# A change to a kernel

A Trainium2 kernel in raw Bass. Each change is traced through the code before it is run; then its result is given, and at the end why.

## The inputs

From the reference program:

~~~python
D_MODEL = 1024
BATCH = 1
SEQ = 512
DEPTH = 1
DEC_BATCH = 8
DEC_SEQ = 8
PAST_LEN = 4096
PAGE_SIZE = 128
D_LRU = D_MODEL // 2
D_RET = D_MODEL - D_LRU
N_LRU_BLOCKS = 8
LRU_BLOCK = D_LRU // N_LRU_BLOCKS
CONV_W = 4
LRU_C = 8.0
N_RET_HEADS = 4
RET_DK = D_RET // N_RET_HEADS
RET_DV = D_RET // N_RET_HEADS
D_QK = N_RET_HEADS * RET_DK
RET_CHUNK = 128
ROPE_BASE = 10000.0
D_IN_PROJ = 2 * D_LRU + 2 * D_QK + 2 * D_RET
SPLITS = (D_LRU, 2 * D_LRU, 2 * D_LRU + D_QK, 2 * D_LRU + 2 * D_QK, 2 * D_LRU + 2 * D_QK + D_RET)
N_EXPERT_GROUPS = 4
EXPERTS_PER_GROUP = 4
N_EXPERTS = N_EXPERT_GROUPS * EXPERTS_PER_GROUP
TOP_K_IN_GROUP = 2
D_EXPERT = 256
NORM_EPS = 1e-6
GN_EPS = 1e-5
kernel_name = 'hymba_rglru_retention_hmoe_step'
F32 = jnp.float32
~~~

The reference program's inputs, by name, type and shape:

~~~text
x_prompt: float32 [1, 512, 1024]
x_sample: float32 [8, 8, 1024]
state_conv: float32 [1, 8, 3, 512]
state_lru: float32 [1, 8, 512]
state_ret: float32 [1, 8, 4, 128, 128]
c_prompt: float32 [1, 1024]
c_sample: float32 [8, 1024]
w_mod: float32 [1, 1024, 6144]
b_mod: float32 [1, 6144]
norm_pre_mix: float32 [1, 1024]
norm_post_mix: float32 [1, 1024]
norm_pre_ffn: float32 [1, 1024]
norm_post_ffn: float32 [1, 1024]
w_in: float32 [1, 1024, 3072]
conv_w: float32 [1, 4, 512]
conv_b: float32 [1, 512]
w_rgate: float32 [1, 8, 64, 64]
b_rgate: float32 [1, 8, 64]
w_igate: float32 [1, 8, 64, 64]
b_igate: float32 [1, 8, 64]
lru_lambda: float32 [1, 512]
ret_gn_w: float32 [1, 512]
w_out: float32 [1, 1024, 1024]
w_router_group: float32 [1, 1024, 4]
b_router_group: float32 [1, 4]
w_router_expert: float32 [1, 1024, 16]
b_router_expert: float32 [1, 16]
w_exp_gate: float32 [1, 16, 1024, 256]
w_exp_up: float32 [1, 16, 1024, 256]
w_exp_down: float32 [1, 16, 256, 1024]
~~~

## The kernel

This version passes the check below. Parts that the changes do not touch are left out, as marked.

~~~python
import math
from contextlib import ExitStack
import numpy as np
import concourse.bass as bass
from concourse import mybir
ALU = mybir.AluOpType
# ... lines 7 to 12 stand in the diff
DB, DT = 8, 8
NS = DB * DT
NTOK = SEQ + NS
KT = D // P
DL = 512
MT = DL // P
CONVW = 4
NH = 4
DK = 128
PAST = 4096
NE = 16
NG = 4
EPG = 4
FE = 256
FT = FE // P
NORM_EPS = 1e-6
GN_EPS = 1e-5
TILES = SEQ // P + 1
SROWS = NS
# ... lines 32 to 37 stand in the diff
GAMMA_STEP = [math.exp(DT * g) for g in LOG_G]
C_ID = 0
C_MP = C_ID + P
C_MS = C_MP + P
C_COS = C_MS + NS
C_SIN = C_COS + TILES * 64
C_DQ = C_SIN + TILES * 64
# ... lines 45 to 51 stand in the diff
    c[:, C_ID:C_ID + P] = np.eye(P)
    c[:, C_MP:C_MP + P] = i[:, None] <= i[None, :]
    s = np.arange(NS)
# ... lines 55 to 57 left out
    inv = np.float32(10000.0) ** (-np.arange(half, dtype=np.float32) / np.float32(half))
    for t in range(TILES):
        pos = (t * P + i if t < TILES - 1 else PAST + i % DT).astype(np.float32)
        ang = (pos[:, None] * inv[None, :].astype(np.float32)).astype(np.float32)
        c[:, C_COS + t * 64:C_COS + (t + 1) * 64] = np.cos(ang.astype(np.float64))
        c[:, C_SIN + t * 64:C_SIN + (t + 1) * 64] = np.sin(ang.astype(np.float64))
    for h in range(NH):
        c[:, C_DQ + h] = np.exp((i + 1) * LOG_G[h]) * DK ** -0.5
        c[:, C_DQ + NH + h] = np.exp((i % DT + 1) * LOG_G[h]) * DK ** -0.5
        c[:, C_DK + h] = np.exp(-(i + 1) * LOG_G[h])
        c[:, C_DK + NH + h] = np.exp(-(i % DT + 1) * LOG_G[h])
# ... lines 69 to 77 stand in the diff
    out += [("in", 1, 0), ("in", 1, 1)] + [("mod", 2, k) for k in range(KT)]
    out += [("in", c, h) for c in range(2, 6) for h in range(2)]
    out += [("out", n, h) for n in range(2) for h in range(2)]
    for e in range(NE):
        out += [("wg", e, 0), ("wu", e, 0), ("wd", e, 0)]
    return out
def used_up(piece):
    kind, a, b = piece
    if kind == "mod":
        return {0: 0, 1: 10, 2: 30}[a] + b
    if kind == "in":
# ... lines 89 to 95 stand in the diff
    slot, before, nth = {}, {}, {}
    for p in weight_pieces():
        s = min(range(SLOTS), key=lambda j: held[j][0])
        slot[p], before[p] = s, held[s][1]
        uses[s] += 1
        nth[p] = uses[s]
        held[s] = (used_up(p), p)
    return slot, before, nth
def build(nc, x_prompt, x_sample, state_conv, state_lru, state_ret, c_prompt, c_sample, w_mod, b_mod,
          norm_pre_mix, norm_post_mix, norm_pre_ffn, norm_post_ffn, w_in, conv_w, conv_b, w_rgate,
          b_rgate, w_igate, b_igate, lru_lambda, ret_gn_w, w_out, w_router_group, b_router_group,
          w_router_expert, b_router_expert, w_exp_gate, w_exp_up, w_exp_down, consts,
          y_prompt, y_sample, conv_prompt, lru_prompt, ret_prompt, conv_sample, lru_sample,
# ... lines 109 to 119 stand in the diff
        ring = sb("ring", [P, SLOTS, SLOT])
        hy = sb("hy", [P, MT, NTOK])
        outbT = sb("outbT", [P, NH, NTOK])
        rowsT = sb("rowsT", [P, 416])
        con = sb("con", [P, NCONST])
        modT = sb("modT", [P, 4, 4, 32])
        wgate = sb("wgate", [P, 2, MT, 64])
        gnw = sb("gnw", [P, DL])
        wrt = sb("wrt", [P, KT, NG + NE])
        brt = sb("brt", [P, NG + NE])
        ss = sb("ss", [P, 4, TILES, 2])
        softp = sb("softp", [P, 8, MT])
        gst = sb("gst", [P, NH, 6])
        gmv = sb("gmv", [P, NH, 2])
        grs = sb("grs", [P, NH])
# ... lines 135 to 140 stand in the diff
        arena = sb("arena", [P, 14336])
        def region(at, *dims):
            v = arena[:, at:at + int(np.prod(dims))]
            if len(dims) == 2:
                v = v.rearrange("p (a b) -> p a b", b=dims[1])
            return v
        xn = region(0, TILES, D)
        bm = region(5120, NMOD, 512)
        nm = region(6656, NMOD, 512)
        crow = hy[0:32, 0:2, :].rearrange("p a b -> p (a b)")[:, 0:D]
        par = hy[0:8, 2, 0:DL]
        srow = hy[0:32, 3, 0:DL]
        xr = [region(8192 + i * XRW, XRW) for i in range(2)]
        xc = [region(9408 + i * NTOK, NTOK) for i in range(2)]
        ge = [region(10560 + i * NTOK, NTOK) for i in range(2)]
        R, I, Q = (region(11712 + i * NTOK, NTOK) for i in range(3))
        A = region(13440, NTOK)
        Z = ge[1]
        qs, ks, tB, tS, kr1, vv1, gg1, kr0, vv0, gg0, qr, S, qT, kT, sm, ob = (
            region(i * 512, 512) for i in range(16))
        kr, vv, gg = [kr0, kr1], [vv0, vv1], [gg0, gg1]
        s0 = [region(0, DB, DK), region(1024, DB, DK)]
        vblk = region(2048, DB, DK)
        tab = {n: region(8192 + i * D, D)
               for i, n in enumerate(("g1p", "g1s", "a2p", "a2s", "s2p", "s2s"))}
        tab["g2p"], tab["g2s"] = tab["a2p"], tab["a2s"]
        t1 = region(3072, D)
        u2 = [region(4096, D), region(5120, D)]
        junk = region(6144, D)
        Y = region(0, TILES, D)
# ... lines 171 to 181 stand in the diff
        cT = rowsT[:, 0:256].rearrange("p (k r) -> p k r", r=32)
        parT = rowsT[:, 256:288].rearrange("p (m r) -> p m r", r=8)
# ... lines 184 to 192 left out
        landed = [sem(f"landed{i}") for i in range(SLOTS)]
# ... lines 194 to 248 left out
        s_x1 = sem("s_x1")
        s_xsq = sem("s_xsq")
        s_u2 = sem("s_u2")
        s_u2T = sem("s_u2T")
        s_u2Te = sem("s_u2Te")
        s_rtr = sem("s_rtr")
        s_lg = sem("s_lg")
# ... lines 256 to 261 stand in the diff
        s_hTp = sem("s_hTp")
        s_hTe = sem("s_hTe")
        s_dn = sem("s_dn")
        s_y = sem("s_y")
        s_fsq = sem("s_fsq")
        s_g2 = sem("s_g2")
        s_fin = sem("s_fin")
        s_store = sem("s_store")
# ... lines 270 to 275 stand in the diff
        s_dev = sem("s_dev")
        s_msum = sem("s_msum")
# ... lines 278 to 283 left out
        used = {}
        for p in weight_pieces():
            kind, a, b = p
            if kind == "mod":
                used[p] = (s_mod, KT * a + b + 1)
            elif kind == "in":
                used[p] = (s_xr, MT * (a + 1)) if a < 2 else (s_proj, 4 * (TILES - 1) + a - 1)
# ... lines 291 to 299 stand in the diff
        def spread(eng, parts, done):
            for name, k in parts:
                eng.dma_start(tab[name + "p"], mod_rows_dram[0:1, k * D:(k + 1) * D]
                              .to_broadcast([P, D])).then_inc(done, 16)
                for b in range(DB):
                    eng.dma_start(tab[name + "s"][b * DT:(b + 1) * DT, :],
# ... lines 306 to 314 stand in the diff
                dst = ring[:, slot[p], :]
                if kind == "mod":
                    src = w_mod[0, b * P:(b + 1) * P, a * 2048:(a + 1) * 2048]
                elif kind in ("in", "out"):
                    w = w_in if kind == "in" else w_out
                    src = w[0, b * 4 * P:(b + 1) * 4 * P, a * 512:(a + 1) * 512].rearrange(
                        "(k p) n -> p k n", p=P)
                    dst = dst.rearrange("p (k n) -> p k n", n=512)
                elif kind == "wd":
                    src = w_exp_down[0, a].rearrange("(k p) n -> p k n", p=P)
                    dst = dst.rearrange("p (k n) -> p k n", n=D)
                else:
                    w = w_exp_gate if kind == "wg" else w_exp_up
# ... lines 328 to 333 stand in the diff
            pool.memset(ss[:], 1.0).then_inc(s_zero, 1)
            pool.memset(eps[:, 0:1], NORM_EPS).then_inc(s_zero, 1)
# ... lines 336 to 354 left out
            for j in range(4):
                pool.dma_start(bm[32 * j:32 * j + 32, :, :],
                               b_mod.rearrange("a (g j n) -> a g j n", g=NMOD, j=4)[:, :, j, :]
                               .to_broadcast([32, NMOD, 512])).then_inc(s_bm, 16)
            for gq, j0, w in ((0, 2, norm_pre_mix), (1, 0, norm_post_mix), (2, 0, norm_pre_ffn),
                              (2, 2, norm_post_ffn)):
                for j in range(2):
                    q0 = 32 * (j0 + j)
                    pool.dma_start(nm[q0:q0 + 32, gq, :], w[0:1, j * 512:(j + 1) * 512]
                                   .to_broadcast([32, 512])).then_inc(s_bm, 16)
            for gi, w in enumerate((w_rgate, w_igate)):
                wv = w[0].rearrange("(m a) j k -> a j m k", a=2)
                for a in range(2):
                    pool.dma_start(wgate[64 * a:64 * a + 64, gi, :, :], wv[a]).then_inc(s_wg, 16)
            pool.dma_start(gnw[:], ret_gn_w.to_broadcast([P, DL])).then_inc(s_misc, 16)
# ... lines 370 to 373 left out
            pool.dma_start(brt[:, 0:NG], b_router_group.to_broadcast([P, NG])).then_inc(s_misc, 16)
            pool.dma_start(brt[:, NG:], b_router_expert.to_broadcast([P, NE])).then_inc(s_misc, 16)
# ... lines 376 to 395 left out
            for h in range(NH):
# ... lines 397 to 408 left out
                pool.tensor_tensor(
                    out=vblk[0:NS], in0=vv[0][0:NS, None, h * DK:(h + 1) * DK].to_broadcast([NS, DB, DK]),
                    in1=con[0:NS, C_BM:C_BM + DB].unsqueeze(2).to_broadcast([NS, DB, DK]),
# ... lines 412 to 416 left out
            pool.wait_ge(s_snew, 2 * NH)
            pool.dma_start(ret_sample[0, :, NH - 1].rearrange("b k e -> k b e"),
# ... lines 419 to 424 stand in the diff
        def _(pe):
            def mm(out, lhsT, rhs, first, last):
                return nc.tensor.matmul(out, lhsT, rhs, start=first, stop=last)
            def turn(out, src):
                return nc.tensor.transpose(out, src, ident[0:src.shape[0], 0:src.shape[0]])
# ... lines 430 to 432 left out
            for k in range(KT):
                turn(bank[0][:, 32 * k:32 * k + 32], crow[:, k * P:(k + 1) * P])
            for m in range(MT):
                turn(bank[0][:, 256 + 8 * m:264 + 8 * m], par[:, m * P:(m + 1) * P])
            for m in range(MT):
                last = turn(bank[0][:, 288 + 32 * m:320 + 32 * m], srow[:, m * P:(m + 1) * P])
# ... lines 439 to 614 left out
            for t in range(TILES + 1):
                steps = [lambda: turn_qk(t - 1), lambda: scores(t - 1), lambda: outputs(t - 1),
# ... lines 617 to 626 left out
            def out_proj(t):
# ... lines 628 to 631 left out
                if t >= 2:
                    pe.wait_ge(s_x1, t - 1)
                for c in range(2):
                    for k in range(KT):
                        w = weights(pe, ("out", c, k // 4)).rearrange("p (k n) -> p k n", n=512)
                        src = hy[:, k] if k < MT else outbT[:, k - MT]
# ... lines 638 to 640 left out
            def turn_u2(t):
                n = rows(t)
                pe.wait_ge(s_u2, t + 1)
                if t == 0:
                    pe.wait_ge(s_snew, 2 * NH)
                else:
                    pe.wait_ge(s_u2Te, 2 * t)
                for hf in range(2):
                    for k in range(4):
                        last = turn(bank[4 + hf][:, k * P:k * P + n],
                                    u2[t % 2][0:n, (4 * hf + k) * P:(4 * hf + k + 1) * P])
                    last.then_inc(s_u2T, 1)
                pe.wait_ge(s_u2Te, 2 * t + 2)
# ... lines 654 to 656 left out
                else:
                    pe.wait_ge(s_lg, t)
                for k in range(KT):
                    last = mm(bank[6][0:n, 0:NG + NE], uT[:, k, t * P:t * P + n], wrt[:, k, :],
                              k == 0, k == KT - 1)
                last.then_inc(s_rtr, 1)
            for t in range(TILES + 1):
                if t < TILES:
# ... lines 665 to 712 stand in the diff
                return nc.scalar.activation(out, src, func, **kw).then_inc(done, 1)
            act.dma_start(x[:, 0:TILES - 1, :], x_prompt[0].rearrange("(t p) d -> p t d", p=P))\
# ... lines 715 to 717 left out
            act.dma_start(con[:], consts).then_inc(s_con, 16)
            act.wait_ge(s_c, 32)
            f(crow, crow, ACT.Silu, s_silu)
            act.wait_ge(s_zero, 4)
            act.wait_ge(s_x, 32)
            for t in range(TILES):
                n = rows(t)
# ... lines 725 to 788 left out
            def take(t, c):
                n = rows(t)
                kind = NH * (t == TILES - 1)
                act.wait_ge(s_proj, 4 * t + c + 1)
                if c < 2:
                    dst, col = ((qs, C_DQ), (ks, C_DK))[c]
# ... lines 795 to 850 left out
            def square_x(t):
                n = rows(t)
                act.wait_ge(s_x1, t + 1)
                f(junk[0:n], x[0:n, t], ACT.Square, s_xsq, accum_out=ss[0:n, 2, t, 0:1])
                act.wait_ge(s_xsq, t + 1)
                f(ss[0:n, 2, t, 0:1], ss[0:n, 2, t, 0:1], ACT.Sqrt, s_x1rms, scale=1.0 / D,
                  bias=eps[0:n, 0:1])
            def take_u2T(t):
                n = rows(t)
                for hf in range(2):
                    act.wait_ge(s_u2T, 2 * t + hf + 1)
                    f(uT[:, 4 * hf:4 * hf + 4, t * P:t * P + n],
                      bank[4 + hf][:].rearrange("p (k i) -> p k i", i=P)[:, :, 0:n], ACT.Copy,
                      s_u2Te)
            for t in range(TILES + 1):
# ... lines 866 to 904 stand in the diff
            v = nc.vector
            count = [0]
            def link(ins):
                count[0] += 1
                ins.then_inc(s_vec, 1)
                dve.wait_ge(s_vec, count[0])
# ... lines 911 to 923 left out
            v.tensor_scalar(softp[:, 2], softp[:, 1], 1.0, None, ALU.add).then_inc(s_spin, 1)
# ... lines 925 to 936 left out
            def mod_rows(gq, b):
# ... lines 938 to 942 left out
                dve.wait_ge(s_mod, KT * (gq + 1))
# ... lines 944 to 950 left out
            for k in range(1, KT, 2):
                if k == 7:
                    dve.wait_ge(s_uTp, 8)
                v.tensor_scalar(uT[:, k, 0:SEQ], bank[k % 7 + 1][:],
                                modT[:, k % 4, 2 + k // 4, 0:1], modT[:, k % 4, k // 4, 0:1],
                                ALU.mult, ALU.add).then_inc(s_uTd, 1)
# ... lines 957 to 989 left out
            def rg_lru(m):
# ... lines 991 to 1007 left out
                v.tensor_tensor_scan(hy[:, m], A, I, 0.0, ALU.mult, ALU.add).then_inc(s_lru, 1)
# ... lines 1009 to 1031 left out
            def rotate(t, c):
                n = rows(t)
                src, dst = ((qs, qr), (ks, kr[t % 2]))[c]
# ... lines 1035 to 1053 left out
                v.tensor_tensor(out=halves(dst)[:, :, 1], in0=halves(dst)[:, :, 1],
                                in1=halves(tB)[:, :, 1], op=ALU.add).then_inc(s_rot, 1)
# ... lines 1056 to 1065 left out
            def advance(t):
                dve.wait_ge(s_kv, t + 1)
                dve.wait_ge(s_o, t + 1)
                if t == 0:
                    src = bank[5]
                else:
                    link(v.tensor_tensor(out=tS, in0=S, in1=bank[5][:], op=ALU.add))
                    src = tS
# ... lines 1074 to 1130 left out
            def after_mixer(t):
# ... lines 1132 to 1144 left out
                v.tensor_tensor(out=x[0:n, t], in0=x[0:n, t], in1=t1[0:n], op=ALU.add)\
                    .then_inc(s_x1, 1)
                dve.wait_ge(s_x1rms, t + 1)
# ... lines 1148 to 1153 stand in the diff
                v.tensor_tensor(out=u2[t % 2][0:n], in0=u2[t % 2][0:n],
                                in1=tab["s2" + tag(t)][0:n], op=ALU.add).then_inc(s_u2, 1)
            def take_logits(t):
                n = rows(t)
# ... lines 1158 to 1163 stand in the diff
                if t < TILES:
                    after_mixer(t)
                if t:
                    take_logits(t - 1)
            dve.wait_ge(s_lg, TILES)
            T5 = [P, TILES, NG]
            lg, le = logit[:, :, 0:NG], logit[:, :, NG:]
            rev = con[:, C_REV:C_REV + NG][:, None, :].to_broadcast(T5)
            def tt(out, a, b, op):
                link(v.tensor_tensor(out=out, in0=a, in1=b, op=op))
            def first_max(src, top, onehot):
                link(v.tensor_reduce(out=top, in_=src, axis=AX.X, op=ALU.max))
                tt(onehot, src, top.unsqueeze(2).to_broadcast(T5), ALU.is_equal)
                tt(onehot, onehot, rev, ALU.mult)
# ... lines 1178 to 1183 stand in the diff
                tt(rsel, le.rearrange("p t (g e) -> p t g e", e=EPG)[:, :, :, e], rgrp, ALU.mult)
                link(v.tensor_reduce(out=rin[:, :, e], in_=rsel, axis=AX.X, op=ALU.add))
            first_max(rin, rm1, roh1)
            link(v.tensor_scalar(rsel, roh1, -3.0e38, None, ALU.mult))
            link(v.tensor_scalar(rin2, roh1, -1.0, 1.0, ALU.mult, ALU.add))
            tt(rin2, rin2, rin, ALU.mult)
# ... lines 1190 to 1236 stand in the diff
                link(v.reciprocal(ss[0:n, 3, t, 0:1], ss[0:n, 3, t, 0:1]))
                if t == 0:
                    dve.wait_ge(s_g2, 16 * 9)
                link(v.scalar_tensor_tensor(
                    out=Y[0:n, t], in0=Y[0:n, t], scalar=ss[0:n, 3, t, 0:1],
                    in1=tab["g2" + tag(t)][0:n], op0=ALU.mult, op1=ALU.mult))
                v.tensor_tensor(out=x[0:n, t], in0=x[0:n, t], in1=Y[0:n, t], op=ALU.add)\
                    .then_inc(s_fin, 1)
_INS = ['x_prompt', 'x_sample', 'state_conv', 'state_lru', 'state_ret', 'c_prompt', 'c_sample',
# ... lines 1246 to 1248 left out
        'w_exp_gate', 'w_exp_up', 'w_exp_down']
# ... lines 1250 to 1262 left out
    for i, shape in enumerate(_OUTS):
# ... lines 1264 to 1267 left out
~~~

## The check

Each version is built for the chip and then run in the instruction-level simulator with its race detector on. The run must end, and the outputs must be finite and agree with the reference within bounds. A version can fail by a data race, a semaphore race, a deadlock, NaN or inf, wrong values, a read of memory that it has not written, or a refusal by the build. The simulator fills memory that was never written with NaN and refuses most reads of bytes that still belong to an earlier tile.

## Change 1, to the kernel above

~~~diff
--- before.py
+++ after.py
@@ -7,6 +7,9 @@
 ACT = mybir.ActivationFunctionType
 AX = mybir.AxisListType
 F32 = mybir.dt.float32
+F16 = mybir.dt.float16
+I32 = mybir.dt.int32
+U32 = mybir.dt.uint32
 P = 128
 D = 1024
 SEQ = 512
@@ -32,6 +35,8 @@
 XRW = 3 + SEQ + DB * (3 + DT)
 NMOD = 3
 SLOTS = 9
+CAPACITY = P
+AHEAD = 3
 SLOT = 2048
 LOG_G = [math.log1p(-(2.0 ** (-5.0 - h))) for h in range(NH)]
 GAMMA_CHUNK = [math.exp(P * g) for g in LOG_G]
@@ -45,7 +50,14 @@
 C_DK = C_DQ + 2 * NH
 C_BM = C_DK + 2 * NH
 C_REV = C_BM + DB
-NCONST = C_REV + NG
+C_TRI = C_REV + NG
+C_IOTA = C_TRI + P
+C_TOK = C_IOTA + P
+C_VALID = C_TOK + TILES
+C_BASE = C_VALID + TILES
+NCONST = C_BASE + NE
+def rows(t):
+    return P if t < TILES - 1 else SROWS
 def shape_constants():
     c = np.zeros((P, NCONST), np.float32)
     i = np.arange(P)
@@ -69,9 +81,13 @@
     for b in range(DB):
         c[b * DT:(b + 1) * DT, C_BM + b] = 1.0
     c[:, C_REV:C_REV + NG] = NG - np.arange(NG)
+    c[:, C_TRI:C_TRI + P] = i[:, None] < i[None, :]
+    c[:, C_IOTA:C_IOTA + P] = 1 + i
+    for t in range(TILES):
+        c[:, C_TOK + t] = t * P + i
+        c[:, C_VALID + t] = i < rows(t)
+    c[:, C_BASE:C_BASE + NE] = P * np.arange(NE)
     return c
-def rows(t):
-    return P if t < TILES - 1 else SROWS
 def weight_pieces():
     out = [("mod", 0, k) for k in range(KT)]
     out += [("in", 0, 0), ("in", 0, 1)] + [("mod", 1, k) for k in range(KT)]
@@ -89,7 +105,7 @@
         return {0: 15.5, 1: 35.5}.get(a, 50 + a)
     if kind == "out":
         return 60
-    return 70 + a + (0.5 if kind == "wd" else 0)
+    return 70 + a + (1.5 if kind == "wd" else 0)
 def place_pieces():
     held = [(-1 + s * 0.01, None) for s in range(SLOTS)]
     uses = [0] * SLOTS
@@ -109,11 +125,13 @@
           ret_sample):
     slot, before, nth = place_pieces()
     with ExitStack() as ctx:
-        def sb(name, shape):
-            return ctx.enter_context(nc.sbuf_tensor(name, shape, F32))
+        def sb(name, shape, dt=F32):
+            return ctx.enter_context(nc.sbuf_tensor(name, shape, dt))
         def sem(name):
             return ctx.enter_context(nc.semaphore(name))
         mod_rows_dram = nc.dram_tensor("mod_rows_dram", (1 + DB, 6 * D), F32, kind="Internal").ap()
+        u2_dram = nc.dram_tensor("u2_dram", (NTOK, D), F32, kind="Internal").ap()
+        slots_dram = nc.dram_tensor("slots_dram", (NE * P, D), F32, kind="Internal").ap()
         bank = [ctx.enter_context(nc.psum_tensor(f"bank{i}", [P, 512], F32)) for i in range(8)]
         x = sb("x", [P, TILES, D])
         uT = sb("uT", [P, KT, NTOK])
@@ -135,6 +153,13 @@
         tails = sb("tails", [P, MT, 36])
         logit = sb("logit", [P, TILES, NG + NE])
         gates = sb("gates", [P, TILES, NE])
+        tri = sb("tri", [P, P], F16)
+        ones = sb("ones", [P, P], F16)
+        tok = sb("tok", [P, TILES], F16)
+        sel = sb("sel", [P, TILES, NE], F16)
+        over = sb("over", [P, 1], I32)
+        slot_tok = sb("slot_tok", [P, NE], U32)
+        tok_slot = sb("tok_slot", [P, 2, TILES], U32)
         tailrow = sb("tailrow", [36, DL])
         rtb = sb("rtb", [P, 168])
         eps = sb("eps", [P, 2])
@@ -171,11 +196,22 @@
         hb = [region(5120 + i * FE, FE) for i in range(2)]
         hg = [region(5632 + i * FE, FE) for i in range(2)]
         hT = [region(6144 + i * FE, FE) for i in range(2)]
-        yj = region(6656, D)
+        xg = [region(i * D, D) for i in range(2)]
+        xgT = [region(2048 + i * D, KT, P) for i in range(2)]
+        eo = [region(6656 + i * D, D) for i in range(2)]
+        hit = [arena[:, 8704 + i * 320:8704 + (i + 1) * 320].bitcast(F16)
+               .rearrange("p (t s) -> p t s", s=P) for i in range(2)]
+        og = [[region(5120 + (2 * i + k) * D, D) for k in range(2)] for i in range(2)]
+        yj = region(9216, D)
         gx = rtb[:, 0:25].rearrange("p (t g) -> p t g", g=5)
         rtop, rtmp, rm1, rm2 = (rtb[:, 25 + 5 * i:30 + 5 * i] for i in range(4))
         rgrp, rsel, rin, rin2, roh1, roh2 = (
             rtb[:, 48 + 20 * i:68 + 20 * i].rearrange("p (t g) -> p t g", g=NG) for i in range(6))
+        oh = [region(13200 + i * TILES * NE, TILES, NE) for i in range(2)]
+        rank, rank1, place = (region(13200 + i * TILES * NE, TILES, NE) for i in range(2, 5))
+        count1 = region(13600, 1)
+        gcol = region(13640, TILES, 1)
+        slotf = region(13616, TILES)
         ident = con[:, C_ID:C_ID + P]
         cosv = con[:, C_COS:C_COS + TILES * 64].rearrange("p (t d) -> p t d", d=64)
         sinv = con[:, C_SIN:C_SIN + TILES * 64].rearrange("p (t d) -> p t d", d=64)
@@ -256,6 +292,31 @@
         s_gexp = sem("s_gexp")
         s_gin = sem("s_gin")
         s_gates = sem("s_gates")
+        s_u2st = sem("s_u2st")
+        s_half = sem("s_half")
+        s_rsel = sem("s_rsel")
+        s_rank = sem("s_rank")
+        s_over = sem("s_over")
+        s_hit = sem("s_hit")
+        s_tokn = sem("s_tokn")
+        s_idx = sem("s_idx")
+        s_xg = [sem("s_xg0"), sem("s_xg1")]
+        s_xgT = sem("s_xgT")
+        s_xgTa = sem("s_xgTa")
+        s_xgTd = sem("s_xgTd")
+        s_in = sem("s_in")
+        s_hs = sem("s_hs")
+        s_hm = sem("s_hm")
+        s_ht = sem("s_ht")
+        s_hte = sem("s_hte")
+        s_down = sem("s_down")
+        s_eoa = sem("s_eoa")
+        s_eod = sem("s_eod")
+        s_ost = [sem("s_ost0"), sem("s_ost1")]
+        s_place = sem("s_place")
+        s_og = [sem("s_og0"), sem("s_og1")]
+        s_f = sem("s_f")
+        s_fw = sem("s_fw")
         s_h1 = sem("s_h1")
         s_h1e = sem("s_h1e")
         s_h2 = sem("s_h2")
@@ -270,6 +331,10 @@
         s_ssto = sem("s_ssto")
         s_yout = sem("s_yout")
         s_tl = sem("s_tl")
+        s_fb = sem("s_fb")
+        s_sp = sem("s_sp")
+        s_hit0 = sem("s_hit0")
+        s_gcol = sem("s_gcol")
         s_xrms = sem("s_xrms")
         s_root = sem("s_root")
         s_var = sem("s_var")
@@ -291,9 +356,13 @@
             elif kind == "out":
                 used[p] = (s_out, TILES)
             elif kind in ("wg", "wu"):
-                used[p] = (s_h1, TILES * (a + 1))
+                used[p] = (s_in, a + 1)
             else:
-                used[p] = (s_dn, TILES * (a + 1))
+                used[p] = (s_down, a + 1)
+        expert_pieces = [p for p in weight_pieces() if p[0] in ("wg", "wu", "wd")]
+        early = [p for p in expert_pieces if before[p][0] not in ("wg", "wu", "wd")]
+        late = expert_pieces[len(early):]
+        assert early == expert_pieces[:SLOTS]
         def weights(eng, piece):
             eng.wait_ge(landed[slot[piece]], 16 * nth[piece])
             return ring[:, slot[piece], :]
@@ -306,9 +375,12 @@
                                   mod_rows_dram[1 + b:2 + b, k * D:(k + 1) * D]
                                   .to_broadcast([DT, D])).then_inc(done, 16)
         block = ctx.enter_context(nc.Block())
+        def overflow(eng):
+            eng.wait_ge(s_over, 1)
+            return eng.value_load(over[0:1, 0:1], min_val=0, max_val=1) > 0
         @block.sync
         def _(sp):
-            for p in weight_pieces():
+            def load(p):
                 kind, a, b = p
                 if before[p] is not None:
                     sp.wait_ge(*used[before[p]])
@@ -328,6 +400,21 @@
                     src = w[0, a].rearrange("(k p) n -> p k n", p=P)
                     dst = dst.rearrange("p (k n) -> p k n", n=FE)
                 sp.dma_start(dst, src).then_inc(landed[slot[p]], 16)
+            for p in weight_pieces():
+                if p not in late:
+                    load(p)
+            with sp.If(overflow(sp)):
+                for p in early:
+                    sp.wait_ge(landed[slot[p]], 16 * nth[p])
+                with sp.Fori(0, NE) as e:
+                    sp.wait_ge(s_y, e * TILES)
+                    for j, (w, n) in enumerate(((w_exp_gate, FE), (w_exp_up, FE), (w_exp_down, D))):
+                        sp.dma_start(ring[:, j, :].rearrange("p (k n) -> p k n", n=n),
+                                     w[0, bass.ds(e, 1)].rearrange("a (k p) n -> p (a k) n", p=P))\
+                            .then_inc(s_fw, 16)
+            with sp.Else():
+                for p in late:
+                    load(p)
         @block.gpsimd
         def _(pool):
             pool.memset(hy[0:32, 0:2, :], 0.0).then_inc(s_zero, 1)
@@ -419,6 +506,31 @@
                            s0[(NH - 1) % 2]).then_inc(s_ssto, 16)
             pool.wait_ge(s_u2, TILES)
             spread(pool, (("g2", 5),), s_g2)
+            pool.wait_ge(s_u2st, 16 * TILES)
+            with pool.If(overflow(pool)):
+                pool.nop()
+            with pool.Else():
+                for e in range(NE):
+                    pool.wait_ge(s_idx, e + 1)
+                    if e >= 2:
+                        pool.wait_ge(s_xgT, e - 1)
+                    pool.indirect_dma_start(
+                        out=xg[e % 2], out_offset=None, in_=u2_dram,
+                        in_offset=bass.IndirectOffsetOnAxis(ap=slot_tok[:, e:e + 1], axis=0))\
+                        .then_inc(s_xg[e % 2], 16)
+                pool.wait_ge(s_place, 1)
+                for k in range(2):
+                    pool.wait_ge(s_ost[k], 16 * NE // 2)
+                for t in range(TILES):
+                    n = rows(t)
+                    if t >= 2:
+                        pool.wait_ge(s_f, t - 1)
+                    for k in range(2):
+                        pool.indirect_dma_start(
+                            out=og[t % 2][k][0:n], out_offset=None, in_=slots_dram,
+                            in_offset=bass.IndirectOffsetOnAxis(ap=tok_slot[0:n, k, t:t + 1],
+                                                                axis=0))\
+                            .then_inc(s_og[t % 2], 16)
             pool.wait_ge(s_store, 16 * 5)
             pool.wait_ge(s_ssto, 16 * NH)
         @block.tensor
@@ -665,48 +777,107 @@
                     out_proj(t)
                 if t:
                     turn_u2(t - 1)
-            def expert_in(i):
-                e, t = divmod(i, TILES)
-                n = rows(t)
-                wg = weights(pe, ("wg", e, 0)).rearrange("p (k n) -> p k n", n=FE)
-                wu = weights(pe, ("wu", e, 0)).rearrange("p (k n) -> p k n", n=FE)
-                if i < 2:
-                    pe.wait_ge(s_x1, TILES)
-                else:
-                    pe.wait_ge(s_h2, i - 1)
-                for j, w in enumerate((wg, wu)):
+            pe.wait_ge(s_rsel, 1)
+            pe.wait_ge(s_half, 3)
+            pe.wait_ge(s_x1, TILES)
+            pe.wait_ge(s_u2Te, 2 * TILES)
+            pe.wait_ge(s_lg, TILES)
+            for t in range(TILES):
+                for j in range(t + 1):
+                    mm(bank[7][:, t * NE:(t + 1) * NE], tri[:] if j == t else ones[:], sel[:, j],
+                       j == 0, j == t)
+            for j in range(TILES):
+                last = mm(bank[7][:, TILES * NE:(TILES + 1) * NE], ones[:], sel[:, j], j == 0,
+                          j == TILES - 1)
+            last.then_inc(s_rank, 1)
+            with pe.If(overflow(pe)):
+                wg = ring[:, 0, :].rearrange("p (k n) -> p k n", n=FE)
+                wu = ring[:, 1, :].rearrange("p (k n) -> p k n", n=FE)
+                wd = ring[:, 2, :].rearrange("p (k n) -> p k n", n=D)
+                with pe.Fori(0, NE) as e:
+                    pe.wait_ge(s_fw, (e + 1) * 48)
+                    for t in range(TILES):
+                        n = rows(t)
+                        pe.wait_ge(s_h2, e * TILES + t)
+                        for j, w in enumerate((wg, wu)):
+                            for k in range(KT):
+                                last = mm(bank[0][0:n, j * FE:(j + 1) * FE],
+                                          uT[:, k, t * P:t * P + n], w[:, k, :], k == 0,
+                                          k == KT - 1)
+                        last.then_inc(s_h1, 1)
+                        pe.wait_ge(s_h2, e * TILES + t + 1)
+                        for k in range(FT):
+                            last = turn(bank[2][:, k * P:k * P + n],
+                                        hg[0][0:n, k * P:(k + 1) * P])
+                        last.then_inc(s_hTp, 1)
+                        pe.wait_ge(s_hTe, e * TILES + t + 1)
+                        pe.wait_ge(s_y, e * TILES + t)
+                        for c in range(2):
+                            for k in range(FT):
+                                last = mm(bank[4 + c][0:n, :], hT[0][:, k * P:k * P + n],
+                                          wd[:, k, c * 512:(c + 1) * 512], k == 0, k == FT - 1)
+                        last.then_inc(s_dn, 1)
+            with pe.Else():
+                def slot_tokens(e):
+                    pe.wait_ge(s_hit, e + 1)
+                    if e >= 1:
+                        pe.wait_ge(s_idx, e)
+                    for t in range(TILES):
+                        last = mm(bank[7][:, 128:129], hit[e % 2][:, t, :], tok[:, t:t + 1],
+                                  t == 0, t == TILES - 1)
+                    last.then_inc(s_tokn, 1)
+                def turn_input(e):
+                    pe.wait_ge(s_xg[e % 2], 16 * (e // 2 + 1))
+                    if e >= 1:
+                        pe.wait_ge(s_xgTa, e)
+                        pe.wait_ge(s_xgTd, e)
                     for k in range(KT):
-                        last = mm(bank[i % 2][0:n, j * FE:(j + 1) * FE], uT[:, k, t * P:t * P + n],
-                                  w[:, k, :], k == 0, k == KT - 1)
-                last.then_inc(s_h1, 1)
-            def expert_out(i):
-                e, t = divmod(i, TILES)
-                n = rows(t)
-                wd = weights(pe, ("wd", e, 0)).rearrange("p (k n) -> p k n", n=D)
-                pe.wait_ge(s_h2, i + 1)
-                if i >= 1:
-                    pe.wait_ge(s_hTe, i)
-                else:
-                    pe.wait_ge(s_x1, TILES)
-                for k in range(FT):
-                    last = turn(bank[2][:, k * P:k * P + n], hg[i % 2][0:n, k * P:(k + 1) * P])
-                last.then_inc(s_hTp, 1)
-                pe.wait_ge(s_hTe, i + 1)
-                if i >= 2:
-                    pe.wait_ge(s_y, i - 1)
-                elif i == 0:
-                    pe.wait_ge(s_lg, TILES)
-                    pe.wait_ge(s_u2Te, 2 * TILES)
-                for c in range(2):
+                        last = turn(bank[2 + k // 4][:, (k % 4) * P:(k % 4 + 1) * P],
+                                    xg[e % 2][:, k * P:(k + 1) * P])
+                    last.then_inc(s_xgT, 1)
+                def expert_in(e):
+                    wg = weights(pe, ("wg", e, 0)).rearrange("p (k n) -> p k n", n=FE)
+                    wu = weights(pe, ("wu", e, 0)).rearrange("p (k n) -> p k n", n=FE)
+                    pe.wait_ge(s_xgTa, e + 1)
+                    pe.wait_ge(s_xgTd, e + 1)
+                    if e >= 2:
+                        pe.wait_ge(s_hm, e - 1)
+                    for j, w in enumerate((wg, wu)):
+                        for k in range(KT):
+                            last = mm(bank[e % 2][:, j * FE:(j + 1) * FE], xgT[e % 2][:, k, :],
+                                      w[:, k, :], k == 0, k == KT - 1)
+                    last.then_inc(s_in, 1)
+                def turn_hidden(e):
+                    pe.wait_ge(s_hm, e + 1)
+                    if e >= 1:
+                        pe.wait_ge(s_hte, e)
                     for k in range(FT):
-                        last = mm(bank[4 + 2 * (i % 2) + c][0:n, :], hT[i % 2][:, k * P:k * P + n],
-                                  wd[:, k, c * 512:(c + 1) * 512], k == 0, k == FT - 1)
-                last.then_inc(s_dn, 1)
-            for i in range(NE * TILES + 1):
-                if i < NE * TILES:
-                    expert_in(i)
-                if i:
-                    expert_out(i - 1)
+                        last = turn(bank[6][:, k * P:(k + 1) * P], hg[e % 2][:, k * P:(k + 1) * P])
+                    last.then_inc(s_ht, 1)
+                def expert_out(e):
+                    wd = weights(pe, ("wd", e, 0)).rearrange("p (k n) -> p k n", n=D)
+                    pe.wait_ge(s_hte, e + 1)
+                    if e >= 1:
+                        pe.wait_ge(s_eoa, e)
+                        pe.wait_ge(s_eod, e)
+                    for c in range(2):
+                        for k in range(FT):
+                            last = mm(bank[4 + c][:], hT[e % 2][:, k * P:(k + 1) * P],
+                                      wd[:, k, c * 512:(c + 1) * 512], k == 0, k == FT - 1)
+                    last.then_inc(s_down, 1)
+                for e in range(AHEAD):
+                    slot_tokens(e)
+                turn_input(0)
+                for e in range(NE):
+                    expert_in(e)
+                    if e + AHEAD < NE:
+                        slot_tokens(e + AHEAD)
+                    if e:
+                        expert_out(e - 1)
+                    if e + 1 < NE:
+                        turn_input(e + 1)
+                    turn_hidden(e)
+                expert_out(NE - 1)
         @block.scalar
         def _(act):
             def f(out, src, func, done, **kw):
@@ -866,39 +1037,78 @@
                 if t < TILES:
                     square_m(t)
                     square_x(t)
+                    act.wait_ge(s_u2, t + 1)
+                    act.dma_start(u2_dram[t * P:t * P + rows(t), :], u2[t % 2][0:rows(t)])\
+                        .then_inc(s_u2st, 16)
                 if t:
                     take_u2T(t - 1)
             act.wait_ge(s_gin, 1)
             f(gx[:, :, 0:NG], gx[:, :, 0:NG], ACT.Exp, s_gexp)
             act.wait_ge(s_gin, 2)
             f(gx[:, :, 4:5], gx[:, :, 4:5], ACT.Exp, s_gexp)
-            for i in range(NE * TILES + 1):
-                if i < NE * TILES:
-                    n = rows(i % TILES)
-                    act.wait_ge(s_h1, i + 1)
-                    if i >= 2:
-                        act.wait_ge(s_h2, i - 1)
-                    f(hb[i % 2][0:n], bank[i % 2][0:n, 0:FE], ACT.Silu, s_h1e)
-                if i:
-                    n = rows((i - 1) % TILES)
-                    act.wait_ge(s_hTp, i)
-                    if i >= 3:
-                        act.wait_ge(s_dn, i - 2)
-                    f(hT[(i - 1) % 2].rearrange("p (k i) -> p k i", i=P)[:, :, 0:n],
-                      bank[2][:, 0:FE].rearrange("p (k i) -> p k i", i=P)[:, :, 0:n], ACT.Copy,
-                      s_hTe)
-            act.wait_ge(s_y, NE * TILES)
+            with act.If(overflow(act)):
+                with act.Fori(0, NE) as e:
+                    for t in range(TILES):
+                        n = rows(t)
+                        act.wait_ge(s_h1, e * TILES + t + 1)
+                        f(hb[0][0:n], bank[0][0:n, 0:FE], ACT.Silu, s_h1e)
+                        act.wait_ge(s_hTp, e * TILES + t + 1)
+                        act.wait_ge(s_dn, e * TILES + t)
+                        f(hT[0].rearrange("p (k i) -> p k i", i=P)[:, :, 0:n],
+                          bank[2][:, 0:FE].rearrange("p (k i) -> p k i", i=P)[:, :, 0:n],
+                          ACT.Copy, s_hTe)
+            with act.Else():
+                def take_input(e):
+                    act.wait_ge(s_xgT, e + 1)
+                    if e >= 2:
+                        act.wait_ge(s_in, e - 1)
+                    f(xgT[e % 2][:, 0:4, :].rearrange("p k i -> p (k i)"), bank[2][:], ACT.Copy,
+                      s_xgTa)
+                def take_out(e):
+                    act.wait_ge(s_down, e + 1)
+                    if e >= 2:
+                        act.wait_ge(s_ost[e % 2], 16 * (e // 2))
+                    f(eo[e % 2][:, 0:512], bank[4][:], ACT.Copy, s_eoa)
+                def store_out(e):
+                    act.wait_ge(s_eoa, e + 1)
+                    act.wait_ge(s_eod, e + 1)
+                    act.dma_start(slots_dram[e * P:(e + 1) * P, :], eo[e % 2])\
+                        .then_inc(s_ost[e % 2], 16)
+                take_input(0)
+                for e in range(NE):
+                    act.wait_ge(s_in, e + 1)
+                    if e >= 2:
+                        act.wait_ge(s_hm, e - 1)
+                    f(hb[e % 2], bank[e % 2][:, 0:FE], ACT.Silu, s_hs)
+                    if e:
+                        take_out(e - 1)
+                    if e + 1 < NE:
+                        take_input(e + 1)
+                    act.wait_ge(s_ht, e + 1)
+                    if e >= 2:
+                        act.wait_ge(s_down, e - 1)
+                    f(hT[e % 2], bank[6][:, 0:FE], ACT.Copy, s_hte)
+                    if e:
+                        store_out(e - 1)
+                take_out(NE - 1)
+                store_out(NE - 1)
+            def store_y(t):
+                act.wait_ge(s_fin, t + 1)
+                dst = (y_prompt[0, t * P:(t + 1) * P, :] if t < TILES - 1
+                       else y_sample.rearrange("b t d -> (b t) d"))
+                act.dma_start(dst, x[0:rows(t), t, :]).then_inc(s_yout, 16)
             for t in range(TILES):
                 n = rows(t)
+                act.wait_ge(s_f, t + 1)
+                if t:
+                    act.wait_ge(s_fsq, t)
                 f(yj[0:n], Y[0:n, t], ACT.Square, s_fsq, accum_out=ss[0:n, 3, t, 0:1])
                 act.wait_ge(s_fsq, t + 1)
                 f(ss[0:n, 3, t, 0:1], ss[0:n, 3, t, 0:1], ACT.Sqrt, s_frms, scale=1.0 / D,
                   bias=eps[0:n, 0:1])
-            for t in range(TILES):
-                act.wait_ge(s_fin, t + 1)
-                dst = (y_prompt[0, t * P:(t + 1) * P, :] if t < TILES - 1
-                       else y_sample.rearrange("b t d -> (b t) d"))
-                act.dma_start(dst, x[0:rows(t), t, :]).then_inc(s_yout, 16)
+                if t:
+                    store_y(t - 1)
+            store_y(TILES - 1)
             act.wait_ge(s_yout, 16 * TILES)
         @block.vector
         def _(dve):
@@ -1148,6 +1358,7 @@
                 link(v.reciprocal(ss[0:n, 2, t, 0:1], ss[0:n, 2, t, 0:1]))
                 if t >= 2:
                     dve.wait_ge(s_u2T, 2 * (t - 1))
+                    dve.wait_ge(s_u2st, 16 * (t - 1))
                 link(v.scalar_tensor_tensor(
                     out=u2[t % 2][0:n], in0=x[0:n, t], scalar=ss[0:n, 2, t, 0:1],
                     in1=tab["a2" + tag(t)][0:n], op0=ALU.mult, op1=ALU.mult))
@@ -1158,6 +1369,9 @@
                 dve.wait_ge(s_rtr, t + 1)
                 v.tensor_tensor(out=logit[0:n, t], in0=bank[6][0:n, 0:NG + NE], in1=brt[0:n],
                                 op=ALU.add).then_inc(s_lg, 1)
+            v.tensor_copy(tri[:], con[:, C_TRI:C_TRI + P]).then_inc(s_half, 1)
+            v.memset(ones[:], 1.0).then_inc(s_half, 1)
+            v.tensor_copy(tok[:], con[:, C_TOK:C_TOK + TILES]).then_inc(s_half, 1)
             v.memset(logit[:], 0.0).then_inc(s_tl, 1)
             dve.wait_ge(s_tl, 3 * MT + 1)
             for t in range(TILES + 1):
@@ -1178,6 +1392,7 @@
                 link(v.tensor_reduce(out=rtmp, in_=onehot, axis=AX.X, op=ALU.max))
                 tt(onehot, onehot, rtmp.unsqueeze(2).to_broadcast(T5), ALU.is_equal)
             first_max(lg, rtop, rgrp)
+            tt(rgrp, rgrp, con[:, C_VALID:C_VALID + TILES].unsqueeze(2).to_broadcast(T5), ALU.mult)
             v.tensor_tensor(out=gx[:, :, 0:NG], in0=lg, in1=rtop.unsqueeze(2).to_broadcast(T5),
                             op=ALU.subtract).then_inc(s_gin, 1)
             for e in range(EPG):
@@ -1190,47 +1405,119 @@
             tt(rin2, rin2, rsel, ALU.add)
             first_max(rin2, rm2, roh2)
             v.tensor_tensor(out=gx[:, :, 4], in0=rm2, in1=rm1, op=ALU.subtract).then_inc(s_gin, 1)
+            for k, r in enumerate((roh1, roh2)):
+                link(v.tensor_tensor(
+                    out=oh[k].rearrange("p t (g e) -> p t g e", e=EPG),
+                    in0=r[:, :, None, :].to_broadcast([P, TILES, NG, EPG]),
+                    in1=rgrp.unsqueeze(3).to_broadcast([P, TILES, NG, EPG]), op=ALU.mult))
+            v.tensor_tensor(out=sel[:], in0=oh[0], in1=oh[1], op=ALU.add).then_inc(s_rsel, 1)
             dve.wait_ge(s_gexp, 2)
             link(v.tensor_reduce(out=rtop, in_=gx[:, :, 0:NG], axis=AX.X, op=ALU.add))
             link(v.tensor_scalar(rtmp, gx[:, :, 4], 1.0, None, ALU.add))
             tt(rtmp, rtmp, rtop, ALU.mult)
             link(v.reciprocal(rm1, rtmp))
             tt(rm2, gx[:, :, 4], rm1, ALU.mult)
-            tt(roh1, roh1, rm1.unsqueeze(2).to_broadcast(T5), ALU.mult)
-            tt(roh2, roh2, rm2.unsqueeze(2).to_broadcast(T5), ALU.mult)
-            tt(roh1, roh1, roh2, ALU.add)
-            gv = gates[:].rearrange("p t (g e) -> p t g e", e=EPG)
-            for gi in range(NG):
-                last = v.tensor_tensor(out=gv[:, :, gi, :], in0=roh1,
-                                       in1=rgrp[:, :, gi:gi + 1].to_broadcast([P, TILES, EPG]),
-                                       op=ALU.mult)
-            last.then_inc(s_gates, 1)
-            dve.wait_ge(s_gates, 1)
-            for i in range(NE * TILES + 1):
-                if i < NE * TILES:
-                    e, t = divmod(i, TILES)
+            dve.wait_ge(s_rank, 1)
+            link(v.tensor_reduce(out=count1, in_=bank[7][:, TILES * NE:(TILES + 1) * NE], axis=AX.X,
+                                 op=ALU.max))
+            v.tensor_scalar(over[:], count1, float(CAPACITY), None, ALU.is_gt).then_inc(s_over, 1)
+            with dve.If(overflow(dve)):
+                gv = lambda r: r.rearrange("p t (g e) -> p (t g) e", e=EPG)
+                w16 = lambda w: w.unsqueeze(2).to_broadcast([P, TILES, NE])
+                v.tensor_tensor(out=oh[0], in0=oh[0], in1=w16(rm1), op=ALU.mult).then_inc(s_fb, 1)
+                v.tensor_tensor(out=oh[1], in0=oh[1], in1=w16(rm2), op=ALU.mult).then_inc(s_fb, 1)
+                dve.wait_ge(s_fb, 2)
+                v.tensor_tensor(out=gates[:], in0=oh[0], in1=oh[1], op=ALU.add).then_inc(s_fb, 1)
+                v.memset(Y.rearrange("p t d -> p (t d)"), 0.0).then_inc(s_fb, 1)
+                dve.wait_ge(s_fb, 4)
+                with dve.Fori(0, NE) as e:
+                    dve.wait_ge(s_h2, e * TILES)
+                    v.tensor_copy(gcol, gates[:, :, bass.ds(e, 1)]).then_inc(s_gcol, 1)
+                    dve.wait_ge(s_gcol, e + 1)
+                    for t in range(TILES):
+                        n = rows(t)
+                        dve.wait_ge(s_h1e, e * TILES + t + 1)
+                        dve.wait_ge(s_hTp, e * TILES + t)
+                        v.scalar_tensor_tensor(out=hg[0][0:n], in0=hb[0][0:n],
+                                               scalar=gcol[0:n, t, 0:1],
+                                               in1=bank[0][0:n, FE:2 * FE], op0=ALU.mult,
+                                               op1=ALU.mult).then_inc(s_h2, 1)
+                        dve.wait_ge(s_dn, e * TILES + t + 1)
+                        dve.wait_ge(s_y, e * TILES)
+                        for c in range(2):
+                            o = Y[0:n, t, c * 512:(c + 1) * 512]
+                            last = v.tensor_tensor(out=o, in0=o, in1=bank[4 + c][0:n], op=ALU.add)
+                        last.then_inc(s_y, 1)
+                dve.wait_ge(s_y, NE * TILES)
+                dve.engine_nop().then_inc(s_f, TILES)
+            with dve.Else():
+                steps = [0]
+                def then(ins):
+                    steps[0] += 1
+                    ins.then_inc(s_sp, 1)
+                    dve.wait_ge(s_sp, steps[0])
+                ranks = bank[7][:, 0:TILES * NE].rearrange("p (t e) -> p t e", e=NE)
+                then(v.scalar_tensor_tensor(out=rank1.rearrange("p t e -> p (t e)"),
+                                            in0=bank[7][:, 0:TILES * NE], scalar=1.0,
+                                            in1=sel[:].rearrange("p t e -> p (t e)"), op0=ALU.add,
+                                            op1=ALU.mult))
+                v.tensor_tensor(out=place, in0=ranks, in1=con[:, None, C_BASE:C_BASE + NE]
+                                .to_broadcast([P, TILES, NE]), op=ALU.add).then_inc(s_hit0, 1)
+                dve.wait_ge(s_hit0, 1)
+                def hits(e):
+                    if e >= 2:
+                        dve.wait_ge(s_tokn, e - 1)
+                    shape = [P, TILES, P]
+                    v.tensor_tensor(out=hit[e % 2],
+                                    in0=con[:, None, C_IOTA:C_IOTA + P].to_broadcast(shape),
+                                    in1=rank1[:, :, e:e + 1].to_broadcast(shape),
+                                    op=ALU.is_equal).then_inc(s_hit, 1)
+                def numbers(e):
+                    dve.wait_ge(s_tokn, e + 1)
+                    v.tensor_copy(slot_tok[:, e:e + 1], bank[7][:, 128:129]).then_inc(s_idx, 1)
+                def take_input(e):
+                    dve.wait_ge(s_xgT, e + 1)
+                    if e >= 2:
+                        dve.wait_ge(s_in, e - 1)
+                    v.tensor_copy(xgT[e % 2][:, 4:8, :].rearrange("p k i -> p (k i)"), bank[3][:])\
+                        .then_inc(s_xgTd, 1)
+                def take_out(e):
+                    dve.wait_ge(s_down, e + 1)
+                    if e >= 2:
+                        dve.wait_ge(s_ost[e % 2], 16 * (e // 2))
+                    v.tensor_copy(eo[e % 2][:, 512:1024], bank[5][:]).then_inc(s_eod, 1)
+                for e in range(AHEAD):
+                    hits(e)
+                    numbers(e)
+                for k in range(2):
+                    then(v.tensor_tensor(out=oh[k], in0=oh[k], in1=place, op=ALU.mult))
+                    then(v.tensor_reduce(out=slotf, in_=oh[k], axis=AX.X, op=ALU.add))
+                    last = v.tensor_copy(tok_slot[:, k], slotf)
+                    then(last) if k == 0 else last.then_inc(s_place, 1)
+                take_input(0)
+                for e in range(NE):
+                    if e + AHEAD < NE:
+                        hits(e + AHEAD)
+                    dve.wait_ge(s_hs, e + 1)
+                    if e >= 2:
+                        dve.wait_ge(s_ht, e - 1)
+                    v.tensor_tensor(out=hg[e % 2], in0=hb[e % 2], in1=bank[e % 2][:, FE:2 * FE],
+                                    op=ALU.mult).then_inc(s_hm, 1)
+                    if e + AHEAD < NE:
+                        numbers(e + AHEAD)
+                    if e:
+                        take_out(e - 1)
+                    if e + 1 < NE:
+                        take_input(e + 1)
+                take_out(NE - 1)
+                for t in range(TILES):
                     n = rows(t)
-                    dve.wait_ge(s_h1e, i + 1)
-                    if i >= 2:
-                        dve.wait_ge(s_hTp, i - 1)
-                    v.scalar_tensor_tensor(out=hg[i % 2][0:n], in0=hb[i % 2][0:n],
-                                           scalar=gates[0:n, t, e:e + 1],
-                                           in1=bank[i % 2][0:n, FE:2 * FE], op0=ALU.mult,
-                                           op1=ALU.mult).then_inc(s_h2, 1)
-                if i:
-                    e, t = divmod(i - 1, TILES)
-                    n = rows(t)
-                    dve.wait_ge(s_dn, i)
-                    if e:
-                        dve.wait_ge(s_y, i - TILES)
-                    for c in range(2):
-                        o = Y[0:n, t, c * 512:(c + 1) * 512]
-                        src = bank[4 + 2 * ((i - 1) % 2) + c][0:n]
-                        if e == 0:
-                            last = v.tensor_copy(o, src)
-                        else:
-                            last = v.tensor_tensor(out=o, in0=o, in1=src, op=ALU.add)
-                    last.then_inc(s_y, 1)
+                    dve.wait_ge(s_og[t % 2], 32 * (t // 2 + 1))
+                    then(v.tensor_scalar(Y[0:n, t], og[t % 2][0][0:n], rm1[0:n, t:t + 1], None,
+                                         ALU.mult))
+                    v.scalar_tensor_tensor(out=Y[0:n, t], in0=og[t % 2][1][0:n],
+                                           scalar=rm2[0:n, t:t + 1], in1=Y[0:n, t], op0=ALU.mult,
+                                           op1=ALU.add).then_inc(s_f, 1)
             for t in range(TILES):
                 n = rows(t)
                 dve.wait_ge(s_frms, t + 1)
~~~

### Trace

1. Hunks in order.
 - Dtypes and constants: `CAPACITY`, `AHEAD`, columns `C_TRI` to `C_BASE`; `rows` moves up.
 - `used_up` for "wd" becomes +1.5, which changes `ring` placement.
 - New DRAM `u2_dram`, `slots_dram`; SBUF `tri, ones, tok, sel, over, slot_tok, tok_slot`.
 - Arena views `xg, xgT, eo, hit, og, yj, oh, rank1, place, count1, gcol, slotf`.
 - New semaphores, some in pairs (`s_xg, s_ost, s_og`), some single (`s_u2st`).
 - `used` and the early/late split; `overflow`; SP, Pool, PE, ACT and DVE each gain an If/Else.
 - ACT stores `u2` rows to `u2_dram`; DVE gains a wait on `s_u2st`.
 - DVE and PE compute ranks in bank 7, then dispatch tokens per expert.

2. Space. Old total: x 20480, uT 18432, ring 73728, hy and outbT 18432, rowsT 1664, con 988*4=3952, modT, wgate and gnw 6144, small tiles 512+640+80, tails/logit/gates 1296, tailrow 2048, rtb/eps 680, arena 57344. With con at 1270*4=5080 and new tiles about 790 bytes, the sum is near 207270 of about 212,800 bytes. It fits.

3. Arena overlaps. `xg` is 0-2048, `xgT` 2048-4096, `u2` 4096-6144, `hb/hg/hT` 5120-6656, `eo` 6656-8704, `hit` 8704-9344, `g2` tables 10240-12288, `oh` to `gcol` 13200-13645. Does `xg` hit the last `s0` store? Pool's `s_ssto` wait for the full `16 * NH` comes only at the end. The old DVE loop wrote Y over the same bytes and its removed lines carry no `s_ssto` wait, so any ordering lies in lines left out, upstream of `s_idx`; nothing printed settles it further. `og` (5120-9216) is gathered after `s_ost[k]` reaches 128 for both k, which follows every use of `eo`, `hT`, `hg`, `hb` and `hit`.

4. Ranks. `tri[p,i] = p<i` is the stationary operand, so the output at i sums `sel` over p<i, and `ones` adds earlier tiles. Values are 0/1 in fp16 into fp32; `tok` reaches at most 639, exact in fp16. Groups in bank 7 run one after another, so a later `first_mm` clearing the bits harms no open group, as the Trainium skill's PSUM page has it. Rows 64-127 of tile 4 are zeroed through `C_VALID`, and `logit` was memset. Values are right.

5. Bank 7 sharing. Could PE write column 128 while DVE reads ranks? `slot_tokens(0)` waits `s_hit` 1, and DVE issues `hits(0)` after waiting both rank reads (`then`, `s_hit0`). Later, PE waits `s_idx` e before group e, and DVE's `numbers` waits `s_tokn` e+1. The two alternate.

6. Expert pipeline, first trips. DVE: hits/numbers 0,1,2; PE: slot_tokens 0,1,2; Pool gathers 0 and 1 on `s_idx` 1 and 2; gather 2 also needs `s_xgT` 1. PE `turn_input(0)` needs `s_xg[0]` 16; ACT and DVE copy banks 2 and 3; `expert_in(0)` needs both at 1. `s_in` 1 gives Silu, `s_hs` 1 gives `s_hm` 1, then `turn_hidden(0)`, `s_ht` 1, `s_hte` 1. PE at e=1 runs `expert_out(0)`, `s_down` 1, and both takers read banks 4 and 5. Middle, e=8: `expert_in(8)` needs `s_hm` 7; `take_out(7)` needs `s_ost[1]` 48, stores 1, 3, 5, already issued. Last: e=15 runs no slot_tokens; `expert_out(15)` then `take_out(15)` and `store_out(15)`. No cycle.

7. Ring. The nine slots hold only pieces with `used_up` at most 60 when expert pieces begin, so the first nine are early and the assertion holds. Late: wg3 over wg0, wu3 over wu0, wd3 over wg1 (wait `s_in` 2), wg4 over wu1, wu4 over wd0 (wait `s_down` 1, from PE's e=1). wu4 is needed at e=4, so SP does not block PE for ever.

8. Paired DMA semaphores. `s_xg[e%2]`: gather e+2 waits `s_xgT` e+1, which follows a wait for gather e in full. `s_ost[e%2]`: `take_out(e)` waits `16*(e//2)` before store e can be issued. `s_og[t%2]`: gathers for t+2 wait `s_f` t+1. On each of these, no later DMA can add to a count that is still awaited.

9. Of the double-buffered DMA streams that the change adds, the `u2` store is the one on a single semaphore. ACT: `act.wait_ge(s_u2, t + 1)` then `act.dma_start(u2_dram[...], u2[t % 2][0:rows(t)]).then_inc(s_u2st, 16)`. DVE: `if t >= 2: ... dve.wait_ge(s_u2st, 16 * (t - 1))`.
 At t=2 DVE wants store 0 finished before it overwrites `u2[0]`, and waits for 16. Is store 1 held back until store 0 has landed? Store 1 is issued once `s_u2` is 2. DVE reaches `s_u2` 2 in `after_mixer(1)`, where t=1 skips the `s_u2st` wait. ACT in between runs `take_u2T(0)`, `square_m(1)` and `square_x(1)`, which wait `s_u2T`, `s_x1` and `s_xsq`; none is a wait on `s_u2st`. The printed lines therefore let stores 0 and 1 be in flight together.

10. What that does. The Trainium skill's DMA page says a completion is up to 16 separate +1 writes from engines that finish independently, that completion is not FIFO per issuing engine, and that with two DMAs in flight on one semaphore a wait for the first's count can be met by the second's early increments. It asks for one semaphore per in-flight slot. Here 16 can be reached with, say, 12 from store 0 and 4 from store 1. At t=3 the wait for 32 can likewise be filled by store 2, and at t=4 the wait for 48 by store 3. Pool's wait for `16 * TILES` is a full total and is sound.

11. Could another wait save it? `dve.wait_ge(s_u2T, 2 * (t - 1))` orders only PE's reads of `u2`. ACT's queue order does not order completion. This stays open on every input, before the overflow branch.

12. Remaining: the fallback memsets Y over `u2[0]` (4096-5120) with only `s_u2st` 48 behind it, so store 4 is not covered. That matters only if an expert takes more than 128 tokens; the mean is 72. Whether the builder accepts every control-flow form cannot be told from the printed lines; nothing printed forbids it.

13. Ranking. First met is the wait of DVE at t=2 on `s_u2st`, which increments of two stores can meet; it is on the taken path whatever the routing. The fallback race is conditional. The expected failure is a semaphore race at `s_u2st`, with the overwrite of `u2` as its consequence; the residual doubt is whether stores on one queue count as ordered for the detector.

Verdict before the run: it fails with a semaphore race (chance of passing: 20 in 100).

### Result

The version failed with a semaphore race.

~~~text
SemaphoreRace: DVE (I-3898) waits for semaphore $183 s_u2st >= 16, which can be met by Activation (I-2885) (incremented it to 16) and also by Activation (I-2898) (incremented it to 32): on hardware the wait may pass after either.
~~~

## Trying a fix

Steps 9 and 10 found it: DVE I-3898 is the t=2 wait for 16 on s_u2st; Activation I-2885 and I-2898 are stores 0 and 1. Each u2 slot needs its own semaphore. Step 12's uncovered fallback store, and store 3 under ACT's hb, get full-total waits.

~~~diff
--- before.py
+++ after.py
@@ -293,5 +293,5 @@
         s_gin = sem("s_gin")
         s_gates = sem("s_gates")
-        s_u2st = sem("s_u2st")
+        s_u2st = [sem("s_u2st0"), sem("s_u2st1")]
         s_half = sem("s_half")
         s_rsel = sem("s_rsel")
@@ -376,4 +376,7 @@
                                   .to_broadcast([DT, D])).then_inc(done, 16)
         block = ctx.enter_context(nc.Block())
+        def u2_stored(eng):
+            for k in range(2):
+                eng.wait_ge(s_u2st[k], 16 * ((TILES + 1 - k) // 2))
         def overflow(eng):
             eng.wait_ge(s_over, 1)
@@ -507,5 +510,5 @@
             pool.wait_ge(s_u2, TILES)
             spread(pool, (("g2", 5),), s_g2)
-            pool.wait_ge(s_u2st, 16 * TILES)
+            u2_stored(pool)
             with pool.If(overflow(pool)):
                 pool.nop()
@@ -1040,5 +1043,5 @@
                     act.wait_ge(s_u2, t + 1)
                     act.dma_start(u2_dram[t * P:t * P + rows(t), :], u2[t % 2][0:rows(t)])\
-                        .then_inc(s_u2st, 16)
+                        .then_inc(s_u2st[t % 2], 16)
                 if t:
                     take_u2T(t - 1)
@@ -1048,4 +1051,5 @@
             f(gx[:, :, 4:5], gx[:, :, 4:5], ACT.Exp, s_gexp)
             with act.If(overflow(act)):
+                u2_stored(act)
                 with act.Fori(0, NE) as e:
                     for t in range(TILES):
@@ -1359,5 +1363,5 @@
                 if t >= 2:
                     dve.wait_ge(s_u2T, 2 * (t - 1))
-                    dve.wait_ge(s_u2st, 16 * (t - 1))
+                    dve.wait_ge(s_u2st[t % 2], 16 * (t // 2))
                 link(v.scalar_tensor_tensor(
                     out=u2[t % 2][0:n], in0=x[0:n, t], scalar=ss[0:n, 2, t, 0:1],
@@ -1423,4 +1427,5 @@
             v.tensor_scalar(over[:], count1, float(CAPACITY), None, ALU.is_gt).then_inc(s_over, 1)
             with dve.If(overflow(dve)):
+                u2_stored(dve)
                 gv = lambda r: r.rearrange("p t (g e) -> p (t g) e", e=EPG)
                 w16 = lambda w: w.unsqueeze(2).to_broadcast([P, TILES, NE])
~~~

DVE now waits 16, 16 and 32 at t=2, 3 and 4 on the slot's own semaphore, and store t waits for s_u2 at t+1, so it follows DVE's wait for store t-2. The full totals are 48 and 32, matching three and two stores. One more semaphore is needed. The main doubt is a later fault that the first one hid, in the expert pipeline or over the last s0 stores, whose ordering is not printed. Chance of passing: 77 in 100.

The patched version passed the check.

The pass confirms that a semaphore for each `u2` slot ends the race on `s_u2st`; the patched version was not run on a chip. The patch cures the fault and keeps two stores in flight. In the fallback, ACT and DVE now also wait for the last stores before they overwrite `u2`. Those two waits were not tested alone, and the result does not show which branch ran. No other place needs mending for this slip.

## Why change 1 failed

The deciding rule is the Trainium skill's DMA page: up to 16 engines post separate increments, so two DMAs in flight on one semaphore can jointly fill a lower count. In the printed lines before the change no DMA read `u2`; PE's transposes were its only readers on another engine, and `s_u2T` covered them.

A chip could be harmed: DVE could overwrite `u2[0]` while store 0 still reads it, putting wrong rows in `u2_dram` (not run).

The trace in hindsight. The forecast was right, for the right cause; steps 9 and 10 decided it. Step 9 has a false detail: "ACT in between runs `take_u2T(0)`". In the loop `take_u2T(t - 1)` follows the store, so `take_u2T(0)` comes after store 1; between stores 0 and 1 stand `square_m(1)` and `square_x(1)`, and the inside of `square_m` is left out. Step 2 also has a wrong addend: `wrt`, `brt`, `ss`, `softp`, `gst`, `gmv` and `grs` come to 1152 bytes, while its "512+640+80" makes 1232, 80 too many; the total of 207270 bytes is right with 1152. The result settles step 13's doubt: the increments of these two stores, on one queue, are not taken as ordered. Step 12 saw the fallback race of `Y` over `u2[0]` with store 4, but not those of ACT's `hb[0]` and DVE's `hg[0]` over `u2[1]` with store 3. In the patched version DVE and ACT wait for both totals inside their fallback branches; none of these races was shown by a run. Step 7 also swaps two placements: `wu0` lies in slot 2 and `wg0` in slot 8, and `min` takes the lower slot of a tie, so `wg3` goes over `wu0` and `wu3` over `wg0`. Both wait for `s_in` 1, so its conclusion holds. Step 3 left the `s0` ordering on left-out lines.

To carry over. When a change adds DMA stores from a double buffer, check whether the next store can be issued before the wait for an earlier one has passed; if it can and they share a semaphore, increments of the next store can fill the count awaited for the earlier one. Give each buffer slot its own semaphore, or order the next store after that wait or after the earlier store's full completion.
